# A change to a kernel

A Trainium2 kernel in Tile for eight cores. Each change is traced through the code before it is run; then its result is given, and at the end why.

## The inputs

From the reference program:

~~~python
D_MODEL = 1024
BATCH = 1
SEQ = 256
DEPTH = 1
N_BRANCH = 4
BRANCH_W = D_MODEL // 4
POOL_WINDOWS = (2, 4, 8, 16)
POOL_GROUPS = len(POOL_WINDOWS)
POOL_GW = BRANCH_W // POOL_GROUPS
SG_HEADS = 4
SG_CHUNK = 128
SG_HD = BRANCH_W // SG_HEADS
CONV_WIDTH = 31
ATT_HEADS = 4
ATT_HD = BRANCH_W // ATT_HEADS
ATT_BLOCK = 128
COL_SIZES = (
    BRANCH_W,
    2 * BRANCH_W,
    2 * BRANCH_W,
    BRANCH_W,
    BRANCH_W,
    BRANCH_W,
    ATT_HEADS,
    N_BRANCH * D_MODEL,
)
COL_TOTAL = int(sum(COL_SIZES))
COL_SPLITS = tuple(int(i) for i in np.cumsum(COL_SIZES)[:-1])
N_EXPERTS = 64
TOP_K = 6
N_GROUPS = 8
TOPK_GROUPS = 4
EXPERT_FF = 256
SHARED_FF = 256
ROUTE_SCALE = 2.5
MOE_CHUNK = 128
EPS = 1e-6
N_MOD = 6
kernel_name = "hybrid_pool_sgmlp_conformer_fox_moe_adaln"
_drawn_inputs = setup_float32
def setup_float32(seed: int = 0) -> dict:
    key = jax.random.key(0)
    ks = jax.random.split(key, 32)
    f32 = jnp.float32
    n = lambda i, shape: jax.random.normal(ks[i], shape, dtype=f32)
    L, D, E = DEPTH, D_MODEL, N_EXPERTS
    return {
        "x": n(0, (BATCH, SEQ, D)),
        "c": n(1, (BATCH, D)),
        "w_in": n(2, (L, D, COL_TOTAL)) * D ** -0.5,
        "b_f": 3.0 + 0.5 * n(3, (L, ATT_HEADS)),
        "pool_w": n(4, (L, POOL_GROUPS, POOL_GW, POOL_GW)) * POOL_GW ** -0.5,
        "pool_scale": 1.0 + 0.1 * n(5, (L, BRANCH_W)),
        "sg_ln_g": 1.0 + 0.1 * n(6, (L, BRANCH_W)),
        "sg_ln_b": 0.02 * n(7, (L, BRANCH_W)),
        "sg_w": n(8, (L, SG_HEADS, SG_CHUNK, SG_CHUNK)) * (0.5 * SG_CHUNK ** -0.5),
        "sg_b": 1.0 + 0.1 * n(9, (L, SG_HEADS, SG_CHUNK)),
        "conv_w": n(10, (L, CONV_WIDTH, BRANCH_W)) * CONV_WIDTH ** -0.5,
        "conv_b": 0.02 * n(11, (L, BRANCH_W)),
        "conv_ln_g": 1.0 + 0.1 * n(12, (L, BRANCH_W)),
        "conv_ln_b": 0.02 * n(13, (L, BRANCH_W)),
        "w_branch": n(14, (L, N_BRANCH, BRANCH_W, D)) * BRANCH_W ** -0.5,
        "w_out": n(15, (L, D, D)) * D ** -0.5,
        "mix_norm_g": 1.0 + 0.1 * n(16, (L, D)),
        "ffn_norm_g": 1.0 + 0.1 * n(17, (L, D)),
        "ada_w": n(18, (L, D, N_MOD * D)) * (0.5 * D ** -0.5),
        "ada_b": 0.02 * n(19, (L, N_MOD * D)),
        "router_w": n(20, (L, D, E)) * D ** -0.5,
        "router_bias": 0.01 * n(21, (L, E)),
        "exp_w1": n(22, (L, E, D, EXPERT_FF)) * D ** -0.5,
        "exp_w3": n(23, (L, E, D, EXPERT_FF)) * D ** -0.5,
        "exp_w2": n(24, (L, E, EXPERT_FF, D)) * EXPERT_FF ** -0.5,
        "shared_w1": n(25, (L, D, SHARED_FF)) * D ** -0.5,
        "shared_w3": n(26, (L, D, SHARED_FF)) * D ** -0.5,
        "shared_w2": n(27, (L, SHARED_FF, D)) * SHARED_FF ** -0.5,
        "final_norm_g": 1.0 + 0.1 * n(28, (D,)),
    }
def setup_float32(seed=0):
    import zlib
    import numpy as np
    out = dict(_drawn_inputs(seed))
    spreads = {}
    factors = {'sg_ln_g': 3.095, 'sg_ln_b': 26.535, 'conv_b': 3.527, 'conv_ln_b': 3.761}
    for name, (base, spread) in spreads.items():
        noise = np.random.default_rng([zlib.crc32(name.encode()), seed]).standard_normal(out[name].shape)
        drawn = base * np.exp(spread * noise) if base else spread * noise
        out[name] = __import__('jax').numpy.asarray(drawn.astype(out[name].dtype))
    for name, factor in factors.items():
        out[name] = (out[name] * factor).astype(out[name].dtype)
    return out
def setup_inputs():
    return {k: jnp.asarray(v).astype(jnp.bfloat16) for k, v in setup_float32(0).items()}
~~~

## The kernel

This version passes the check below. Parts that the changes do not touch are left out, as marked.

~~~python
from contextlib import ExitStack
import numpy as np
import ml_dtypes
import concourse.bass as bass
from concourse import mybir
A8 = ("core_a", "core_b", "hbm")
HEAD = ("core_a", "core_b")
BF = mybir.dt.bfloat16
F32 = mybir.dt.float32
ALU = mybir.AluOpType
AF = mybir.ActivationFunctionType
AX = mybir.AxisListType
EPS = 1e-6
CAP = 64
def input_shard_spec():
    return {
        "c": (None, A8),
        "ada_w": (None, A8, None),
        "sg_ln_g": (None, A8),
        "sg_ln_b": (None, A8),
        "sg_w": (None, HEAD, None, None),
        "sg_b": (None, HEAD, None),
# ... lines 23 to 34 left out
def _constants():
# ... lines 36 to 46 left out
    for g, w in enumerate((2, 4, 8, 16)):
        P = ((t[:, None] > t[None, :] - w) & (t[:, None] <= t[None, :])).astype(np.float64)
        P = P / np.minimum(t + 1, w)[None, :]
# ... lines 50 to 53 left out
def kernel(tc, ins, outs):
    nc = tc.nc
    out = outs[0]
    G = [list(range(8))]
# ... lines 58 to 62 left out
    V, S, T, P, D = nc.vector, nc.scalar, nc.tensor, nc.gpsimd, nc.sync
    stack = ExitStack()
    with tc.sbuf_pool(name="sb", bufs=1) as sb, \
            tc.tile_pool(name="ps", bufs=4, space=bass.MemoryType.PSUM) as pp:
        early = stack.enter_context(tc.sbuf_pool(name="early", bufs=1))
        cnt = [0, 0]
        def tile(shape, dt=F32, name=None):
            cnt[0] += 1
            return sb.tile(shape, dt, name=name or f"t{cnt[0]}")
        def etile(shape, dt=F32, name=None):
            cnt[0] += 1
            return early.tile(shape, dt, name=name or f"t{cnt[0]}")
        def psum(shape, dt=F32, tag=None):
            if tag is None:
                cnt[1] += 1
                tag = ("ps", "acc")[cnt[1] % 2]
            return pp.tile(shape, dt, tag=tag, name=tag)
        Wall = tile([128, 8, 6144], BF, "w_all")
        W13 = Wall[:, :, 0:4096].rearrange("p e (k m f) -> p e k m f", k=8, m=2)
        W2 = Wall[:, :, 4096:6144].rearrange("p e (k f) -> p e k f", k=2)
        room = [7 * 6144 + 6144]
        def wview(n):
            room[0] -= n
            e, o = divmod(room[0], 6144)
            if o + n > 6144:
                room[0] = (e + 1) * 6144 - n
                raise ValueError((e, o, n))
            return Wall[:, e, o:o + n]
# ... lines 91 to 97 left out
        S.dma_start(out=cact_in[:], in_=ins["c"].rearrange("a p -> p a"))
        S.activation(dummy[:], dummy[:], AF.Silu)
        x_sb = wview(2048).rearrange("p (a d) -> p a d", a=2)
        ada1 = wview(2048)
        xin = ins["x"][0].rearrange("(a p) d -> p a d", p=128)
        D.dma_start(out=x_sb[:, 0, :], in_=xin[:, 0, :])
        D.dma_start(out=x_sb[:, 1, :], in_=xin[:, 1, :])
        D.dma_start(out=ada1[:, 0:1024], in_=ins["ada_w"][0, :, 0:1024])
        D.dma_start(out=ada1[:, 1024:2048], in_=ins["ada_w"][0, :, 1024:2048])
# ... lines 107 to 112 left out
        S.dma_start(out=vrow[0:48, :], in_=ins["ada_b"][0].rearrange("(m j) -> m j", j=128))
        S.dma_start(out=vrow[48:56, :], in_=ins["mix_norm_g"][0].rearrange("(m j) -> m j", j=128))
        S.dma_start(out=vrow[56:64, :], in_=ins["ffn_norm_g"][0].rearrange("(m j) -> m j", j=128))
        S.dma_start(out=vrow[64:72, :], in_=ins["final_norm_g"].rearrange("(m j) -> m j", j=128))
# ... lines 117 to 120 left out
        with nc.allow_non_contiguous_dma(reason="one column"):
            D.dma_start(out=wT1[:, :, 96:97], in_=wi[:, :, bass.ds(hd + 2048, 1)])
        D.dma_start(out=wT1[:, :, 0:32], in_=wi[:, :, bass.ds(pid * 32 + 768, 32)])
        D.dma_start(out=wT1[:, :, 32:64], in_=wi[:, :, bass.ds(pid * 32 + 1024, 32)])
        D.dma_start(out=wT1[:, :, 64:96], in_=wi[:, :, bass.ds(pid * 32 + 256, 32)])
        D.dma_start(out=wTM[:, :, 0:32], in_=wi[:, :, bass.ds(pid * 32 + 512, 32)])
        D.dma_start(out=wTM[:, :, 32:64], in_=wi[:, :, bass.ds(pid * 32, 32)])
        D.dma_start(out=wTM[:, :, 64:96], in_=wi[:, :, bass.ds(pid * 32 + 1792, 32)])
        D.dma_start(out=wT2[:, :, 0:64], in_=wi[:, :, bass.ds(hd * 64 + 1280, 64)])
        D.dma_start(out=wT2[:, :, 64:128], in_=wi[:, :, bass.ds(hd * 64 + 1536, 64)])
        small = etile([32, 2], BF, "small")
        cbr = etile([1, 32], BF, "cbr")
        cwr = etile([31, 32], BF, "cwr")
        lngb = etile([128, 2, 2], BF, "lngb")
        bf_t = etile([1, 1], BF, "bf_t")
        sgw = etile([128, 128], BF, "sgw")
        sgb = etile([1, 128], BF, "sgb")
        pmat = etile([128, 384], BF, "pmat")
        pw = etile([64, 4, 64], BF, "pw")
        psc = etile([64, 4], BF, "psc")
        ident_f = etile([128, 128], F32, "ident_f")
        mhalf = tile([128, 2], F32, "mhalf")
        P.memset(mhalf[:], -0.5)
        def rsq(dst, src):
            P.tensor_tensor(dst, src, mhalf[:, 0:dst.shape[1]], ALU.pow)
        Ypad = etile([128, 292], BF, "Ypad")
        P.memset(Ypad[:], 0.0)
        zr = etile([1, 256], F32, "zr")
        P.memset(zr[:], 0.0)
        ones_f = tile([1, 128], F32, "ones_f")
        P.memset(ones_f[:], 1.0)
        cw4f = etile([128, 8], F32, "cw4f")
        P.memset(cw4f[:], 0.0)
        with nc.allow_non_contiguous_dma(reason="small vectors"):
            P.dma_start(out=sgw[:], in_=ins["sg_w"][0, 0])
            P.dma_start(out=cwr[:], in_=ins["conv_w"][0])
            P.dma_start(out=bf_t[:], in_=ins["b_f"][:, :])
            P.dma_start(out=cbr[:], in_=ins["conv_b"][:, :])
        wG = Wall[:, 5, 2048:6144].rearrange("p (k n c) -> p k n c", k=8, n=4)
        def load_gate(n):
            for k in range(0, 8, 4):
                D.dma_start(out=wG[:, k:k + 4, n, :], in_=wi[:, k:k + 4, bass.ds(pid * 128 + (2052 + 1024 * n), 128)])
        load_gate(0)
        load_gate(3)
        wb0 = etile([64, 4, 128], BF, "wb0")
        D.dma_start(out=wb0[:], in_=ins["w_branch"][0, 0].rearrange("(g c) d -> c g d", g=4))
        room[0] = 7 * 6144
        ada2 = wview(4096)
# ... lines 169 to 186 left out
        D.dma_start(out=sw2[:], in_=ins["shared_w2"][0])
        def load_pair(e0):
            for e in (e0, e0 + 1):
                for m, nm in enumerate(("exp_w1", "exp_w3")):
                    v = ins[nm][0, e].rearrange("(k p) f -> p k f", p=128)
                    for k in range(0, 8, 2):
                        D.dma_start(out=W13[:, e, k:k + 2, m, :], in_=v[:, k:k + 2])
            for h in range(2):
                for e in (e0, e0 + 1):
                    v = ins["exp_w2"][0, e].rearrange("(k p) f -> p k f", p=128)
                    for k in range(2):
                        D.dma_start(out=W2[:, e, k, 512 * h:512 * h + 512], in_=v[:, k, 512 * h:512 * h + 512])
# ... lines 199 to 215 left out
        ul_all = tile([128, 8, 130], F32, "ul_all")
        frecv = [tile([128, 8, 128], BF, f"frecv{t}") for t in range(2)]
        x3b_t = [tile([128, 130], mybir.dt.uint16, f"x3b{t}") for t in range(2)]
        x3all_t = [tile([128, 8, 130], mybir.dt.uint16, f"x3all{t}") for t in range(2)]
        x3b, x3all = [t[:].bitcast(BF) for t in x3b_t], [t[:].bitcast(BF) for t in x3all_t]
        man = ExitStack()
        shared = [e1_all, e1b_all, gv_all, *yall, mgT_all, x2all, ul_all, *frecv, *x3all_t]
        with tc.collective(replica_groups=G, shared_outs=[t[:] for t in shared], sems=15) as cc:
            def bcast(sem, o, i, **kw):
                inc = cc.remote_dma_broadcast_einops(o, i, remote_sem=cc.sems[sem], **kw)
                cc.wait_inc(cc.sems[sem], inc, acquire=[o])
            E = mybir.EngineType
            man.enter_context(tc.manual_schedule(engines={E.PE, E.Activation, E.DVE, E.Pool}))
            def warm(n, tag="acc"):
                ps = psum([128, 512], F32, tag)
                for i in range(n):
                    T.matmul(ps[:], ones_b[:], wz[:], start=True, stop=True)
            c_act = etile([128, 1], BF, "c_act")
            xss = etile([128, 2], F32, "xss")
            xn = wview(2048).rearrange("p (a d) -> p a d", a=2)
            xrs = etile([128, 2], F32, "xrs")
            S.activation(c_act[:], cact_in[:], AF.Silu)
            warm(8)
            S.activation(xn[:, 0, :], x_sb[:, 0, :], AF.Square, accum_out=xss[:, 0:1])
            V.scalar_tensor_tensor(xn[:, 1, :], x_sb[:, 1, :], 1.0, x_sb[:, 1, :], ALU.mult, ALU.mult,
                                   accum_out=xss[:, 1:2])
            V.tensor_scalar(xrs[:], xss[:], 1.0 / 1024, EPS, ALU.mult, ALU.add)
            rsq(xrs[:], xrs[:])
            e1p = psum([128, 16])
            for j in range(16):
                T.matmul(e1p[:, j:j + 1], ada1[:, 128 * j:128 * j + 128], c_act[:], start=True, stop=True)
            V.tensor_copy(e1_in[:], e1p[:])
            bcast(0, e1_all[:], e1_in[:], repeat="R p f -> S p R f")
            with nc.allow_non_contiguous_dma(reason="small vectors"):
                P.dma_start(out=sgb[:], in_=ins["sg_b"][0])
                P.dma_start(out=small[:, 0:1], in_=ins["sg_ln_g"].rearrange("a p -> p a"))
                P.dma_start(out=small[:, 1:2], in_=ins["sg_ln_b"].rearrange("a p -> p a"))
                P.dma_start(out=pmat[:], in_=pm_d[bass.ds(hd, 1), :, :].rearrange("a p f -> (a p) f"))
            with nc.allow_non_contiguous_dma(reason="small vectors"):
                P.dma_start(out=lngb[:, 0, :], in_=ins["conv_ln_g"][0].rearrange("(j q) -> q j", j=2))
                P.dma_start(out=lngb[:, 1, :], in_=ins["conv_ln_b"][0].rearrange("(j q) -> q j", j=2))
                P.dma_start(out=pw[:], in_=ins["pool_w"][0].rearrange("g c d -> c g d"))
                P.dma_start(out=psc[:], in_=ins["pool_scale"][0].rearrange("(g c) -> c g", g=4))
            for t in range(2):
                V.tensor_scalar(xn[:, t, :], x_sb[:, t, :], xrs[:, t:t + 1], None, ALU.mult)
            P.tensor_copy(ident_f[:], ident)
            vps = psum([128, 72], BF, "ps")
            T.transpose(vps[:], vrow[:], ident[0:72, 0:72])
            vcol = tile([128, 72], F32, "vcol")
            S.activation(vcol[:], vps[:], AF.Copy)
            xT = []
            for g in range(2):
                xT.append(psum([128, 4, 256], BF, "acc"))
            for t in range(2):
                for k in range(8):
                    T.transpose(xT[k // 4][:, k % 4, 128 * t:128 * t + 128], xn[:, t, 128 * k:128 * k + 128], ident)
            xo = tile([128, 2, 128], BF, "xo")
            V.tensor_copy(xo[:], x_sb[:, :, bass.ds(pid * 128, 128)])
            xop = psum([128, 256], BF, "ps")
            for t in range(2):
                T.transpose(xop[:, 128 * t:128 * t + 128], xo[:, t, :], ident)
            warm(3)
            m1 = etile([128, 16], F32, "m1")
            V.tensor_reduce(m1[:], e1_all[:].rearrange("p r f -> p f r"), AX.X, ALU.add)
            V.tensor_tensor(m1[:], m1[:], vcol[:, 0:16], ALU.add)
            A1 = etile([128, 8], F32, "A1")
            V.scalar_tensor_tensor(A1[:], m1[:, 8:16], 1.0, vcol[:, 48:56], ALU.add, ALU.mult)
            hT = [etile([128, 256], BF, f"hT{k}") for k in range(8)]
            for k in range(8):
                kk = (k % 2) * 4 + k // 2
                src = xT[kk // 4][:, kk % 4, :]
                if k % 2 == 0:
                    V.tensor_scalar(hT[kk][:], src, A1[:, kk:kk + 1], m1[:, kk:kk + 1], ALU.mult, ALU.add)
                else:
                    S.activation(hT[kk][:], src, AF.Identity, bias=m1[:, kk:kk + 1], scale=A1[:, kk:kk + 1])
            xTo = tile([128, 256], F32, "xTo")
            V.tensor_copy(xTo[:], xop[:])
            p1 = psum([128, 256], F32, "acc")
            tm = psum([128, 2, 96], F32, "ps")
            p2 = psum([128, 256], F32, "ps")
# ... lines 296 to 321 left out
            tg = etile([32, 256], F32, "tg")
            S.activation(tg[:], p1[32:64, :], AF.Tanh, scale=0.5)
            V.scalar_tensor_tensor(Ypad[96:128, 32:288], tg[:], 1.0, p1[0:32, :], ALU.add, ALU.mult)
            for jj in range(3):
                lag = 3 - jj
                V.tensor_copy(Ypad[32 * jj:32 * jj + 32, 32 + lag:288 + lag], Ypad[96:128, 32:288])
            fa = etile([1, 256], F32, "fa")
            S.activation(fa[:], p1[96:97, :], AF.Softplus, bias=bff[:], scale=-1.0)
            upl = etile([128, 2, 32], BF, "upl")
            vat = etile([128, 2, 32], BF, "vat")
# ... lines 332 to 337 left out
            ncum = etile([1, 256], F32, "ncum")
            co = psum([128, 2, 32], F32, "acc")
            for t in range(2):
                for i in range(8):
                    off = 32 - 4 * (7 - i) + 128 * t
                    T.matmul(co[:, t, :], Ypad[:, off:off + 128], sd[:, i, :], start=(i == 0), stop=False)
                T.matmul(co[:, t, :], ones_b[0:1, :], cbr[:], start=False, stop=True)
            V.tensor_scalar(qT[:], p2[0:64, :], 0.125, None, ALU.mult)
            V.tensor_copy(kT[:], p2[64:128, :])
# ... lines 347 to 354 left out
            warm(3)
            sp = psum([128, 128], F32, "acc")
            T.matmul(sp[:], qT[:, 0:128], kT[:, 0:128], start=True, stop=False)
            T.matmul(sp[:], ident, negm, start=False, stop=False)
            T.matmul(sp[:], ones_f[:], ncum[:, 0:128], start=False, stop=True)
            sp2 = psum([128, 256], F32, "acc")
            T.matmul(sp2[:], qT[:, 128:256], kT[:], start=True, stop=False)
            T.matmul(sp2[:, 128:256], ident, negm, start=False, stop=False)
            T.matmul(sp2[:], ones_f[:], ncum[:], start=False, stop=True)
            V.tensor_copy(upl[:], tm[:, :, 32:64])
            V.tensor_copy(vat[:], tm[:, :, 64:96])
# ... lines 366 to 368 left out
            sm = etile([128, 2], F32, "sm")
            V.tensor_reduce(mx[:, 0:1], sp[:], AX.X, ALU.max, negate=True)
            smf = etile([32, 2], F32, "smf")
            rs_sb = etile([32, 128], F32, "rs_sb")
            V.tensor_copy(smf[:], small[:])
            V.tensor_copy(rs_sb[:], r2[:])
            V.tensor_reduce(mx[:, 1:2], sp2[:], AX.X, ALU.max, negate=True)
            V.scalar_tensor_tensor(rs_sb[:], r1[:], smf[:, 1:2], rs_sb[:], ALU.mult, ALU.add)
            S.activation(pr[:, 0:128], sp[:], AF.Exp, bias=mx[:, 0:1], accum_out=sm[:, 0:1])
            S.activation(pr[:, 128:384], sp2[:], AF.Exp, bias=mx[:, 1:2], accum_out=sm[:, 1:2])
            S.activation(dummy[:], dummy[:], AF.Silu)
            po = psum([128, 256], F32, "ps")
            T.matmul(po[0:32, :], upl[:, 0, :], pmat[:, 0:256], start=True, stop=False)
            T.matmul(po[0:32, 128:256], upl[:, 1, :], pmat[:, 256:384], start=False, stop=True)
            wb0s = etile([64, 4, 128], BF, "wb0s")
            pwT = etile([64, 4, 64], BF, "pwT")
            P.tensor_tensor(wb0s[:], wb0[:], psc[:].unsqueeze(2).to_broadcast([64, 4, 128]), ALU.mult)
            pps = psum([64, 4, 64], BF, "ps")
            for g in range(4):
                T.transpose(pps[:, g, :], pw[:, g, :], ident[0:64, 0:64])
            def gate_mm(n):
                ps = psum([128, 256], F32, "ps")
                for k in range(8):
                    T.matmul(ps[:], wG[:, k, n, :], hT[k][:], start=(k == 0), stop=(k == 7))
                return ps
            tgt = {}
            def gate_act(n, ps):
                tgt[n] = etile([128, 256], BF, f"tgt{n}")
                S.activation(tgt[n][:], ps[:], AF.Tanh, scale=0.5)
            gp0 = gate_mm(0)
            S.activation(pwT[:], pps[:], AF.Copy)
            gate_act(0, gp0)
            V.reciprocal(sm[:], sm[:])
            V.tensor_scalar(prb[:, 0:128], pr[:, 0:128], sm[:, 0:1], None, ALU.mult)
            V.tensor_scalar(prb[:, 128:384], pr[:, 128:384], sm[:, 1:2], None, ALU.mult)
            sag = etile([128, 2, 2], F32, "sag")
            srs = etile([128, 2], F32, "srs")
            sst = etile([128, 2, 6], F32, "sst")
            cag = etile([128, 2, 2], F32, "cag")
            crs = etile([128, 2], F32, "crs")
            yn = etile([128, 2, 256], BF, "yn")
            cst_ = etile([128, 2, 6], F32, "cstat")
            tp = psum([128, 384], BF, "acc")
            for i in range(3):
                T.transpose(tp[:, 128 * i:128 * i + 128], prb[:, 128 * i:128 * i + 128], ident)
            gp3 = gate_mm(3)
            gate_act(3, gp3)
            for t in range(2):
                V.bn_stats(sst[:, t, :], gv_all[:, :, t, :])
            pT = etile([128, 384], BF, "pT")
            V.tensor_copy(pT[:], tp[:])
            V.tensor_copy(ysrc[0][:], po[0:32, :])
            bcast(2, yall[0][:], ysrc[0][:], repeat="R (p j) f -> S (R p) j f", sizes={"j": 2})
            for t in range(2):
                V.bn_aggr(sag[:, t, :], sst[:, t, :])
            V.tensor_scalar(srs[:], sag[:, :, 1], EPS, None, ALU.add)
            rsq(srs[:], srs[:])
            ao = psum([128, 256], F32, "acc")
            T.matmul(ao[0:32, :], vat[:, 0, :], pT[:, 0:256], start=True, stop=False)
            T.matmul(ao[0:32, 128:256], vat[:, 1, :], pT[:, 256:384], start=False, stop=True)
            for t in range(2):
                V.bn_stats(cst_[:, t, :], yall[2][:, :, t, :])
            V.tensor_copy(ysrc[3][:], ao[0:32, :])
            bcast(4, yall[3][:], ysrc[3][:], repeat="R (p j) f -> S (R p) j f", sizes={"j": 2})
            for t in range(2):
                V.bn_aggr(cag[:, t, :], cst_[:, t, :])
            V.tensor_scalar(crs[:], cag[:, :, 1], EPS, None, ALU.add)
            vh = etile([128, 2, 32], BF, "vh")
            for t in range(2):
                V.tensor_scalar(vh[:, t, :], gvs[:, t, :], sag[:, t, 0:1], srs[:, t:t + 1], ALU.subtract, ALU.mult)
            rsq(crs[:], crs[:])
            e2p = psum([128, 32], F32, "ps")
            for j in range(32):
                T.matmul(e2p[:, j:j + 1], ada2[:, 128 * j:128 * j + 128], c_act[:], start=True, stop=True)
            gp1 = gate_mm(1)
            so = psum([32, 256], F32, "acc")
            for t in range(2):
                T.matmul(so[:, 128 * t:128 * t + 128], vh[:, t, :], wsT[:], start=True, stop=True)
            S.activation(e1b_in[:], e2p[:], AF.Copy)
            bcast(5, e1b_all[:], e1b_in[:], repeat="R p f -> S p R f")
            gate_act(1, gp1)
            st_sb = etile([32, 2, 128], F32, "st_sb")
            V.scalar_tensor_tensor(st_sb[:], so[:].rearrange("c (t s) -> c t s", t=2), smf[:, 0:1],
                                   rs_sb[:].unsqueeze(1).to_broadcast([32, 2, 128]), ALU.mult, ALU.add)
            V.tensor_tensor(ysrc[1][:], st_sb[:].rearrange("c t s -> c (t s)"), ug[:], ALU.mult)
            bcast(3, yall[1][:], ysrc[1][:], repeat="R (p j) f -> S (R p) j f", sizes={"j": 2})
            fps = psum([128, 2, 128], F32, "ps")
            for g in range(4):
                for j in range(2):
                    T.matmul(fps[32 * g:32 * g + 32, j, :], pwT[:, g, j::2], wb0s[:, g, :], start=True, stop=True)
            wbf = etile([128, 2, 128], BF, "wbf")
            S.activation(wbf[:], fps[:], AF.Copy)
            gate_act(2, gate_mm(2))
            for t in range(2):
                V.tensor_scalar(yn[:, t, :].rearrange("p (r c) -> p r c", r=8), yall[2][:, :, t, :], cag[:, t, 0:1],
                                crs[:, t:t + 1], ALU.subtract, ALU.mult)
            lnf = etile([128, 2, 2], F32, "lnf")
            V.tensor_copy(lnf[:], lngb[:])
            prod = {}
            def branch(n):
                bp = psum([128, 256], F32, "acc")
                for j in range(2):
                    w = wbf[:, j, :] if n == 0 else wb[:, n - 1, j, :]
                    y = yln if n == 2 else yall[n]
                    T.matmul(bp[:], w, y[:, j, :], start=(j == 0), stop=(j == 1))
                prod[n] = etile([128, 256], F32, f"prod{n}")
                V.scalar_tensor_tensor(prod[n][:], tgt[n][:], 1.0, bp[:], ALU.add, ALU.mult)
            branch(0)
            branch(3)
            ynp = psum([128, 2, 256], BF, "acc")
            yln = etile([128, 2, 256], BF, "yln")
            for j in range(2):
                for t in range(2):
                    T.transpose(ynp[:, j, 128 * t:128 * t + 128], yn[:, t, 128 * j:128 * j + 128], ident)
            for j in range(2):
                S.activation(yln[:, j, :], ynp[:, j, :], AF.Silu, scale=lnf[:, 0, j:j + 1], bias=lnf[:, 1, j:j + 1])
            V.tensor_tensor(prod[0][:], prod[0][:], prod[3][:], ALU.add)
            branch(1)
            V.tensor_tensor(prod[0][:], prod[0][:], prod[1][:], ALU.add)
            branch(2)
            V.tensor_tensor(mgT[:], prod[0][:], prod[2][:], ALU.add)
            bcast(6, mgT_all[:].rearrange("q j f -> q (j f)") if False else mgT_all[:], mgT[:],
                  repeat="R (p j) f -> S (R p) j f", sizes={"j": 8})
            m2 = tile([128, 4, 8], F32, "m2")
            V.tensor_reduce(m2[:].rearrange("p a b -> p (a b)"), e1b_all[:].rearrange("p r f -> p f r"), AX.X, ALU.add)
            V.tensor_tensor(m2[:].rearrange("p a b -> p (a b)"), m2[:].rearrange("p a b -> p (a b)"), vcol[:, 16:48], ALU.add)
            A2 = tile([128, 8], F32, "A2")
# ... lines 496 to 505 left out
            GMF = tile([128, 3, 128], F32, "GMF")
# ... lines 507 to 509 left out
            wos = tile([128, 8, 128], BF, "wos")
            P.tensor_tensor(wos[:, 5:8], wo[:, 5:8], GMF[:, 0, :].unsqueeze(1).to_broadcast([128, 3, 128]), ALU.mult)
            V.tensor_tensor(wos[:, 0:5], wo[:, 0:5], GMF[:, 0, :].unsqueeze(1).to_broadcast([128, 5, 128]), ALU.mult)
            V.tensor_copy(own[:, 2:3], A2[:, bass.ds(pid, 1)])
            rwA = tile([128, 64], F32, "rwA")
            V.tensor_scalar(rwA[:], rw[:, bass.ds(pid, 1), :].rearrange("p a e -> p (a e)"), own[:, 2:3], None, ALU.mult)
            onef = tile([128, 1], F32, "onef")
            V.memset(onef[:], 1.0)
            rb5 = tile([128, 64], F32, "rb5")
            V.tensor_scalar(rb5[:], rbias[:], 0.5, None, ALU.add)
            warm(4)
            mtp = psum([128, 256], F32, "acc")
            for k in range(8):
                T.matmul(mtp[:], wos[:, k, :], mgT_all[:, k, :], start=(k == 0), stop=(k == 7))
            mxp = psum([128, 256], F32, "acc")
            def mx_mm(t):
                for k in range(8):
                    T.matmul(mxp[:, 128 * t:128 * t + 128], mgT_all[:, k, 128 * t:128 * t + 128], wos[:, k, :],
                             start=(k == 0), stop=(k == 7))
            mx_mm(0)
            x2T = tile([128, 256], F32, "x2T")
            V.tensor_tensor(x2T[:], mtp[:], xTo[:], ALU.add)
            xqT = tile([128, 256], F32, "xqT")
            S.activation(xqT[:], x2T[:], AF.Square)
            up = psum([128, 2, 65], F32, "ps")
            for t in range(2):
                T.matmul(up[:, t, 0:64], x2T[:, 128 * t:128 * t + 128], rwA[:], start=True, stop=True)
            for t in range(2):
                T.matmul(up[:, t, 64:65], xqT[:, 128 * t:128 * t + 128], onef[:], start=True, stop=True)
            V.tensor_copy(ul[:], up[:])
            bcast(8, ul_all[:], ul[:].rearrange("p t e -> p (t e)"), repeat="R p f -> S p R f")
            mx_mm(1)
            x2s = tile([128, 2, 128], F32, "x2s")
            V.tensor_tensor(x2s[:].rearrange("p a d -> p (a d)"), mxp[:], xo[:].rearrange("p a d -> p (a d)"), ALU.add)
            V.tensor_copy(x2b[:], x2s[:])
            bcast(7, x2all[:], x2b[:], repeat="R p t f -> S p R t f")
            xq = tile([128, 128], F32, "xq")
            c0p = psum([128, 64], F32, "ps")
            for k in range(8):
                T.matmul(c0p[:], B2[:, k:k + 1].to_broadcast([128, 128]), rwf[:, k, :], start=(k == 0), stop=(k == 7))
            c0 = tile([128, 64], F32, "c0")
            V.tensor_copy(c0[:], c0p[:])
            warm(6)
            us = tile([128, 2, 65], F32, "us")
            rs2 = tile([128, 2], F32, "rs2")
            ulv = ul_all[:].rearrange("p r (t e) -> p t e r", t=2)
            V.tensor_reduce(rs2[:], ulv[:, :, 64, :], AX.X, ALU.add)
            V.tensor_scalar(rs2[:], rs2[:], 1.0 / 1024, EPS, ALU.mult, ALU.add)
            rsq(rs2[:], rs2[:])
            dg = tile([128, 2, 128], BF, "dg")
            for t in range(2):
                P.tensor_scalar(dg[:, t], ident, rs2[:, t:t + 1], None, ALU.mult)
            V.tensor_reduce(us[:, :, 0:64], ulv[:, :, 0:64, :], AX.X, ALU.add)
            sc = tile([128, 2, 64], F32, "sc")
            for t in range(2):
                V.scalar_tensor_tensor(sc[:, t, :], us[:, t, 0:64], rs2[:, t:t + 1], c0[:], ALU.mult, ALU.add)
            S.activation(sc[:], sc[:], AF.Tanh, scale=0.5)
            x2n = tile([128, 2, 8, 128], BF, "x2n")
            P.tensor_scalar(x2n[:, 0], x2all[:, :, 0, :], rs2[:, 0:1], None, ALU.mult)
            warm(8)
            h2T = [tile([128, 256], BF, f"h2T{k}") for k in range(8)]
            def h2_part(ks):
                for k in ks:
                    ps = psum([128, 256], F32, "ps")
                    for t in range(2):
                        T.matmul(ps[:, 128 * t:128 * t + 128], x2all[:, k, t, :], dg[:, t], start=True, stop=True)
                    S.activation(h2T[k][:], ps[:], AF.Identity, bias=B2[:, k:k + 1], scale=A2[:, k:k + 1])
                    warm(1)
            h2_part(range(8))
            sel = tile([128, 2, 64], F32, "sel")
            V.scalar_tensor_tensor(sel[:], sc[:], 0.5, rb5[:].unsqueeze(1).to_broadcast([128, 2, 64]), ALU.mult, ALU.add)
            selg = sel[:].rearrange("p t (g e) -> p (t g) e", e=8)
# ... lines 582 to 612 left out
            T.matmul(pps[:, 0:8], tri_s, emb[:, 0, :], start=True, stop=True)
            T.matmul(pps[:, 8:16], ones_b[:], emb[:, 0, :], start=True, stop=False)
            T.matmul(pps[:, 8:16], tri_s, emb[:, 1, :], start=False, stop=True)
            T.matmul(pps[:, 16:24], ones_b[:], emb[:, 0, :], start=True, stop=False)
            T.matmul(pps[:, 16:24], ones_b[:], emb[:, 1, :], start=False, stop=True)
            cntf = tile([128, 8], F32, "cntf")
            S.activation(x2n[:, 1], x2all[:, :, 1, :], AF.Copy, scale=rs2[:, 1:2])
            warm(1)
            wsc = tile([128, 2, 64], F32, "wsc")
# ... lines 622 to 631 left out
            fsend = [late.tile([128, 8, 128], BF, name=f"fsend{t}") for t in range(2)]
            def build(n):
                S01 = late.tile([128, 2, n, CAP], BF, name=f"S01_{n}", tag=f"S01_{n}")
                for t in range(2):
                    V.tensor_tensor(S01[:, t], iota.unsqueeze(1).to_broadcast([128, n, CAP]),
                                    posm[:, t, :].unsqueeze(2).to_broadcast([128, n, CAP]), ALU.is_equal)
                return S01
            def selt(S01, n):
                SelG = late.tile([128, 2, n, CAP], BF, name=f"SelG_{n}", tag=f"SelG_{n}")
                SelT = late.tile([128, n // 2, 256], BF, name=f"SelT_{n}", tag=f"SelT_{n}")
                for t in range(2):
                    P.tensor_tensor(SelG[:, t], S01[:, t], gto[:, t, :].unsqueeze(2).to_broadcast([128, n, CAP]), ALU.mult)
                ps = psum([128, n // 2, 256], BF, "ps")
                for t in range(2):
                    for q in range(n // 2):
                        T.transpose(ps[:, q, 128 * t:128 * t + 128],
                                    SelG[:, t, 2 * q:2 * q + 2, :].rearrange("p e c -> p (e c)"), ident)
                V.tensor_copy(SelT[:], ps[:])
                return SelT
            def gather(Sel, n):
                X = []
                for k in range(8):
# ... lines 654 to 656 left out
                    xk = late.tile([128, n * CAP], BF, name=f"X{k}_{n}", tag=f"X{k}_{n}")
                    if k % 2 == 0:
                        V.tensor_scalar(xk[:], ps[:], A2[:, k:k + 1], B2[:, k:k + 1], ALU.mult, ALU.add)
                    else:
                        S.activation(xk[:], ps[:], AF.Identity, bias=B2[:, k:k + 1], scale=A2[:, k:k + 1])
                    X.append(xk)
                return X
            def ffn(q, X, parts=((0, 1),), between=None):
                ab = psum([128, 2, 2, 2, CAP], F32, "ps")
                th = wk.tile([128, 2, 128], F32, tag="th", name="th")
                hid = wk.tile([128, 2, 2, CAP], BF, tag="hid", name="hid")
# ... lines 668 to 681 left out
                return hid
            def down_h(q, hid, yb, h, split=False):
                o = 512 * h
                if split:
# ... lines 686 to 703 left out
            def down(q, hid):
                yb = wk.tile([128, 1024], BF, tag="yb", name="yb")
                for h in range(2):
                    down_h(q, hid, yb, h)
                return yb
            def combine(yb, ST, acc, last=False, order=((0, 0), (1, 0), (0, 1), (1, 1))):
                for t, h in order:
                    T.matmul(acc[t][h][:], ST[:, 128 * t:128 * t + 128], yb[:, 512 * h:512 * h + 512],
                             start=False, stop=last)
            S01 = build(8)
            sa = psum([128, 256], F32, "ps")
# ... lines 715 to 722 left out
            X = gather(S01, 8)
            for t in range(2):
                V.tensor_scalar(em[:, t, :], msel[:, t, :], etop[:, t, 5:6], None, ALU.is_ge)
            for t in range(2):
                V.scalar_tensor_tensor(wsc[:, t, :], sc[:, t, :], 1.0, em[:, t, :], ALU.add, ALU.mult,
                                       accum_out=wsum[:, t:t + 1])
            V.reciprocal(wsum[:], wsum[:])
            gto = tile([128, 2, 8], F32, "gto")
            for t in range(2):
                V.tensor_scalar(gto[:, t, :], wsc[:, t, bass.ds(pid * 8, 8)], wsum[:, t:t + 1], 2.5, ALU.mult, ALU.mult)
            hid0 = ffn(0, X)
            acc = [[psum([128, 512], F32, "acc") for _ in range(2)] for _ in range(2)]
            for t in range(2):
                for h in range(2):
                    T.matmul(acc[t][h][:], shb[:, 128 * t:128 * t + 128], sw2[:, 512 * h:512 * h + 512], start=True, stop=False)
            SelT = selt(S01, 8)
            hid1 = ffn(1, X)
            y0 = down(0, hid0)
            hid2 = ffn(2, X)
            combine(y0, SelT[:, 0], acc)
            y1 = down(1, hid1)
            uc = tile([128, 24], F32, "uc")
# ... lines 745 to 760 left out
            un = tile([128, 2], F32, "un")
            V.tensor_scalar(ub[:], us_[:], 0.5, None, ALU.is_ge, ALU.add, accum_out=un[:, 0:1])
            V.scalar_tensor_tensor(ub[:], us_[:], -9.0, ua[:], ALU.add, ALU.subtract)
            V.tensor_scalar(ub[:], ub[:], 0.0, None, ALU.max)
# ... lines 765 to 767 left out
            y2 = []
            def mid():
                combine(y1, SelT[:, 1], acc)
                y2.append(down(2, hid2))
            hid3 = ffn(3, X, parts=((0,), (1,)), between=mid)
            combine(y2[0], SelT[:, 2], acc)
            y3 = wk.tile([128, 1024], BF, tag="yb", name="yb")
            down_h(3, hid3, y3, 0, split=True)
            down_h(3, hid3, y3, 1, split=True)
            def unit(i):
                e = nc.values_load(cmi[0:1, bass.ds(i, 1)], engines=(E.PE, E.DVE), min_val=0, max_val=7)
                pc = late.tile([128, 2], F32, name="pc", tag="pc")
                V.tensor_scalar(pc[:].unsqueeze(2), posm[:, :, bass.ds(e, 1)], r64[:, bass.ds(i, 1)], None, ALU.subtract)
                Su, Gu = (late.tile([128, 2, CAP], BF, name=n, tag=n) for n in ("Su", "Gu"))
                for t in range(2):
                    V.tensor_scalar(Su[:, t], iota, pc[:, t:t + 1], None, ALU.is_equal)
                for t in range(2):
                    V.tensor_scalar(Gu[:, t], Su[:, t], gto[:, t, bass.ds(e, 1)], None, ALU.mult)
                Xu = late.tile([128, 8, CAP], BF, name="Xu", tag="Xu")
                for g in range(2):
                    ps = psum([128, 4, CAP], F32, "ps")
                    for kk in range(4):
                        for t in range(2):
                            T.matmul(ps[:, kk, :], x2n[:, t, 4 * g + kk, :], Su[:, t], start=(t == 0), stop=(t == 1))
                    for kk in range(4):
                        k = 4 * g + kk
                        if g == 0:
                            V.tensor_scalar(Xu[:, k, :], ps[:, kk, :], A2[:, k:k + 1], B2[:, k:k + 1], ALU.mult, ALU.add)
                        else:
                            S.activation(Xu[:, k, :], ps[:, kk, :], AF.Identity, bias=B2[:, k:k + 1], scale=A2[:, k:k + 1])
                pst = psum([64, 256], BF, "ps")
                for t in range(2):
                    T.transpose(pst[:, 128 * t:128 * t + 128], Gu[:, t, :], ident)
                STu = late.tile([64, 256], BF, name="STu", tag="STu")
                V.tensor_copy(STu[:], pst[:])
                ab = psum([64, 2, 256], F32, "ps")
                for k in range(8):
                    T.matmul(ab[:].rearrange("p m f -> p (m f)"), Xu[:, k, :],
                             W13[:, bass.ds(e, 1), k].rearrange("p a m f -> p (a m f)"), start=(k == 0), stop=(k == 7))
                thu = late.tile([64, 256], F32, name="thu", tag="thu")
                hb = late.tile([64, 256], BF, name="hb", tag="hb")
                S.activation(thu[:], ab[:, 0, :], AF.Silu)
                V.tensor_tensor(hb[:], thu[:], ab[:, 1, :], ALU.mult)
                hps = psum([128, 2, CAP], BF, "ps")
                for f in range(2):
                    T.transpose(hps[:, f, :], hb[:, 128 * f:128 * f + 128], ident[0:64, 0:64])
                hu = late.tile([128, 2, CAP], BF, name="hu", tag="hu")
                V.tensor_copy(hu[:], hps[:])
                yu = late.tile([64, 1024], BF, name="yu", tag="yu")
                for h in range(2):
                    yp = psum([64, 512], F32, "ps")
                    for f in range(2):
                        T.matmul(yp[:], hu[:, f, :], W2[:, bass.ds(e, 1), f, 512 * h:512 * h + 512].rearrange("p a f -> p (a f)"),
                                 start=(f == 0), stop=(f == 1))
                    if h == 0:
                        V.tensor_copy(yu[:, 0:512], yp[:])
                    else:
                        S.activation(yu[:, 512:1024], yp[:], AF.Copy)
                combine(yu, STu, acc)
            man.close()
            nu = nc.values_load(cmi[0:1, 24:25], min_val=0, max_val=24)
            with tc.If(nu > 0):
                unit(0)
                with tc.If(nu > 1):
                    with tc.For_i(1, nu, 1) as i:
                        unit(i)
            man.enter_context(tc.manual_schedule(engines={E.PE, E.Activation, E.DVE, E.Pool}))
            combine(y3, SelT[:, 3], acc, last=True, order=((0, 0), (1, 0), (0, 1), (1, 1)))
            def fview(t, h):
                return fsend[t][:, 4 * h:4 * h + 4, :]
            def evac(t, h, eng):
                a = acc[t][h][:].rearrange("p (r d) -> p r d", r=4)
                if eng is V:
                    V.tensor_copy(fview(t, h), a)
                else:
                    S.activation(fview(t, h), a, AF.Copy)
            evac(0, 0, V)
            evac(1, 0, S)
            warm(8, "ps")
            evac(0, 1, V)
            evac(1, 1, S)
            for t in range(2):
                bcast(9 + t, frecv[t][:], fsend[t][:], rearrange="R p S f -> S p R f")
            x3 = tile([128, 2, 128], F32, "x3")
            rs3 = tile([128, 2], F32, "rs3")
            fos = []
            for t in range(2):
                fo = psum([128, 128], F32, "ps")
                for r in range(8):
                    T.matmul(fo[:], ident, frecv[t][:, r, :], start=(r == 0), stop=(r == 7))
                fos.append(fo)
            for t in range(2):
                V.tensor_tensor(x3[:, t, :], fos[t][:], GMF[:, 1, :], ALU.mult)
                V.tensor_tensor(x3[:, t, :], x3[:, t, :], x2s[:, t, :], ALU.add)
                S.activation(xq[:], x3[:, t, :], AF.Square, accum_out=x3b[t][:, 128:130].bitcast(F32))
                P.tensor_tensor(x3b[t][:, 0:128], x3[:, t, :], GMF[:, 2, :], ALU.mult)
                bcast(11 + t, x3all_t[t][:], x3b_t[t][:], repeat="R p f -> S p R f")
            o = [late.tile([128, 8, 128], BF, name=f"o{t}") for t in range(2)]
            def ss3(t):
                V.tensor_reduce(rs3[:, t:t + 1], x3all[t][:, :, 128:130].bitcast(F32).rearrange("p r f -> p f r"), AX.X, ALU.add)
                V.tensor_scalar(rs3[:, t:t + 1], rs3[:, t:t + 1], 1.0 / 1024, EPS, ALU.mult, ALU.add)
                rsq(rs3[:, t:t + 1], rs3[:, t:t + 1])
            def store(t):
                for h in range(2):
                    ov, iv = o[t][:, 4 * h:4 * h + 4], x3all[t][:, 4 * h:4 * h + 4, 0:128]
                    V.tensor_scalar(ov, iv, rs3[:, t:t + 1], None, ALU.mult)
                    (D, S)[h].dma_start(out=out[0, 128 * t:128 * t + 128, 512 * h:512 * h + 512],
                                        in_=ov.rearrange("p r d -> p (r d)"))
            ss3(0)
            ss3(1)
            store(0)
            store(1)
            man.close()
        stack.close()
~~~

## The check

Each version is built for the chip and then run in the instruction-level simulator with its race detector on. The run must end, and the outputs must be finite and agree with the reference within bounds. A version can fail by a data race, a semaphore race, a deadlock, NaN or inf, wrong values, a read of memory that it has not written, or a refusal by the build. The simulator fills memory that was never written with NaN and refuses most reads of bytes that still belong to an earlier tile. Tile gives a tile its slot at its first write; tiles of one tag take their slots in the order in which the code first writes them, while other ready work may be reordered; a deadlock over slots is found when the kernel is built.

## Change 1, to the kernel above

~~~diff
--- before.py
+++ after.py
@@ -142,7 +142,7 @@
         mhalf = tile([128, 2], F32, "mhalf")
         P.memset(mhalf[:], -0.5)
         def rsq(dst, src):
-            P.tensor_tensor(dst, src, mhalf[:, 0:dst.shape[1]], ALU.pow)
+            P.scalar_tensor_tensor(dst, src, EPS, mhalf[:, 0:dst.shape[1]], ALU.add, ALU.pow)
         Ypad = etile([128, 292], BF, "Ypad")
         P.memset(Ypad[:], 0.0)
         zr = etile([1, 256], F32, "zr")
@@ -236,11 +236,10 @@
             xrs = etile([128, 2], F32, "xrs")
             S.activation(c_act[:], cact_in[:], AF.Silu)
             warm(8)
-            S.activation(xn[:, 0, :], x_sb[:, 0, :], AF.Square, accum_out=xss[:, 0:1])
-            V.scalar_tensor_tensor(xn[:, 1, :], x_sb[:, 1, :], 1.0, x_sb[:, 1, :], ALU.mult, ALU.mult,
+            S.activation(xn[:, 0, :], x_sb[:, 0, :], AF.Square, scale=1.0 / 32, accum_out=xss[:, 0:1])
+            V.scalar_tensor_tensor(xn[:, 1, :], x_sb[:, 1, :], 1.0 / 1024, x_sb[:, 1, :], ALU.mult, ALU.mult,
                                    accum_out=xss[:, 1:2])
-            V.tensor_scalar(xrs[:], xss[:], 1.0 / 1024, EPS, ALU.mult, ALU.add)
-            rsq(xrs[:], xrs[:])
+            rsq(xrs[:], xss[:])
             e1p = psum([128, 16])
             for j in range(16):
                 T.matmul(e1p[:, j:j + 1], ada1[:, 128 * j:128 * j + 128], c_act[:], start=True, stop=True)
@@ -421,8 +420,7 @@
             bcast(2, yall[0][:], ysrc[0][:], repeat="R (p j) f -> S (R p) j f", sizes={"j": 2})
             for t in range(2):
                 V.bn_aggr(sag[:, t, :], sst[:, t, :])
-            V.tensor_scalar(srs[:], sag[:, :, 1], EPS, None, ALU.add)
-            rsq(srs[:], srs[:])
+            rsq(srs[:], sag[:, :, 1])
             ao = psum([128, 256], F32, "acc")
             T.matmul(ao[0:32, :], vat[:, 0, :], pT[:, 0:256], start=True, stop=False)
             T.matmul(ao[0:32, 128:256], vat[:, 1, :], pT[:, 256:384], start=False, stop=True)
@@ -432,11 +430,10 @@
             bcast(4, yall[3][:], ysrc[3][:], repeat="R (p j) f -> S (R p) j f", sizes={"j": 2})
             for t in range(2):
                 V.bn_aggr(cag[:, t, :], cst_[:, t, :])
-            V.tensor_scalar(crs[:], cag[:, :, 1], EPS, None, ALU.add)
             vh = etile([128, 2, 32], BF, "vh")
             for t in range(2):
                 V.tensor_scalar(vh[:, t, :], gvs[:, t, :], sag[:, t, 0:1], srs[:, t:t + 1], ALU.subtract, ALU.mult)
-            rsq(crs[:], crs[:])
+            rsq(crs[:], cag[:, :, 1])
             e2p = psum([128, 32], F32, "ps")
             for j in range(32):
                 T.matmul(e2p[:, j:j + 1], ada2[:, 128 * j:128 * j + 128], c_act[:], start=True, stop=True)
@@ -530,7 +527,7 @@
             x2T = tile([128, 256], F32, "x2T")
             V.tensor_tensor(x2T[:], mtp[:], xTo[:], ALU.add)
             xqT = tile([128, 256], F32, "xqT")
-            S.activation(xqT[:], x2T[:], AF.Square)
+            S.activation(xqT[:], x2T[:], AF.Square, scale=1.0 / 32)
             up = psum([128, 2, 65], F32, "ps")
             for t in range(2):
                 T.matmul(up[:, t, 0:64], x2T[:, 128 * t:128 * t + 128], rwA[:], start=True, stop=True)
@@ -554,7 +551,6 @@
             rs2 = tile([128, 2], F32, "rs2")
             ulv = ul_all[:].rearrange("p r (t e) -> p t e r", t=2)
             V.tensor_reduce(rs2[:], ulv[:, :, 64, :], AX.X, ALU.add)
-            V.tensor_scalar(rs2[:], rs2[:], 1.0 / 1024, EPS, ALU.mult, ALU.add)
             rsq(rs2[:], rs2[:])
             dg = tile([128, 2, 128], BF, "dg")
             for t in range(2):
@@ -832,7 +828,7 @@
                     with tc.For_i(1, nu, 1) as i:
                         unit(i)
             man.enter_context(tc.manual_schedule(engines={E.PE, E.Activation, E.DVE, E.Pool}))
-            combine(y3, SelT[:, 3], acc, last=True, order=((0, 0), (1, 0), (0, 1), (1, 1)))
+            combine(y3, SelT[:, 3], acc, last=True, order=((0, 0), (0, 1), (1, 0), (1, 1)))
             def fview(t, h):
                 return fsend[t][:, 4 * h:4 * h + 4, :]
             def evac(t, h, eng):
@@ -841,11 +837,10 @@
                     V.tensor_copy(fview(t, h), a)
                 else:
                     S.activation(fview(t, h), a, AF.Copy)
-            evac(0, 0, V)
-            evac(1, 0, S)
             warm(8, "ps")
-            evac(0, 1, V)
-            evac(1, 1, S)
+            for t in range(2):
+                evac(t, 0, V)
+                evac(t, 1, S)
             for t in range(2):
                 bcast(9 + t, frecv[t][:], fsend[t][:], rearrange="R p S f -> S p R f")
             x3 = tile([128, 2, 128], F32, "x3")
@@ -859,13 +854,12 @@
             for t in range(2):
                 V.tensor_tensor(x3[:, t, :], fos[t][:], GMF[:, 1, :], ALU.mult)
                 V.tensor_tensor(x3[:, t, :], x3[:, t, :], x2s[:, t, :], ALU.add)
-                S.activation(xq[:], x3[:, t, :], AF.Square, accum_out=x3b[t][:, 128:130].bitcast(F32))
+                S.activation(xq[:], x3[:, t, :], AF.Square, scale=1.0 / 32, accum_out=x3b[t][:, 128:130].bitcast(F32))
                 P.tensor_tensor(x3b[t][:, 0:128], x3[:, t, :], GMF[:, 2, :], ALU.mult)
                 bcast(11 + t, x3all_t[t][:], x3b_t[t][:], repeat="R p f -> S p R f")
             o = [late.tile([128, 8, 128], BF, name=f"o{t}") for t in range(2)]
             def ss3(t):
                 V.tensor_reduce(rs3[:, t:t + 1], x3all[t][:, :, 128:130].bitcast(F32).rearrange("p r f -> p f r"), AX.X, ALU.add)
-                V.tensor_scalar(rs3[:, t:t + 1], rs3[:, t:t + 1], 1.0 / 1024, EPS, ALU.mult, ALU.add)
                 rsq(rs3[:, t:t + 1], rs3[:, t:t + 1])
             def store(t):
                 for h in range(2):
~~~

### Trace

**Step 1, the hunks.**
- a: `rsq` becomes `P.scalar_tensor_tensor(dst, src, EPS, mhalf[...], ALU.add, ALU.pow)` on GpSimd; it touches `dst`, `src` and `mhalf` [128, 2].
- b: both input square sums gain a factor (`scale=1.0 / 32` on ScalarE, `1.0 / 1024` on VectorE); the VectorE scaling into `xrs` goes and `rsq(xrs[:], xss[:])` reads `xss`.
- c: the VectorE add of EPS into `srs` goes; `rsq` reads `sag[:, :, 1]`.
- d: the same for `crs`, with `rsq` reading `cag[:, :, 1]`.
- e: `xqT` is squared with `scale=1.0 / 32`.
- f: the scaling of `rs2` goes.
- g: the last `combine` changes order to (0,0), (0,1), (1,0), (1,1).
- h: the evacuations move after `warm(8, "ps")`; VectorE takes half 0 and ScalarE half 1 of each token tile.
- i: the square sum in `x3b` is scaled, and the scaling of `rs3` goes. No semaphore index or tile shape changes.

**Step 2, arithmetic and operands of hunk a.** Elsewhere the code writes `V.scalar_tensor_tensor(out, in0, scalar, in1, op0, op1)`, as in `A1`, where (m1 + 1.0) * vcol is formed. With that order the new line gives (src + EPS) ** -0.5. The old path formed src/1024 + EPS, or variance + EPS, then the power. The two agree once src arrives as a mean or a variance.

Shapes: `xss`, `sag[:, :, 1]`, `cag[:, :, 1]` and `rs2` are [128, 2], so `mhalf[:, 0:2]` fits. `rs3[:, t:t + 1]` is [128, 1], so `mhalf[:, 0:1]` fits. `mhalf` is filled by `P.memset(mhalf[:], -0.5)` over both columns.

**Step 3, is the engine allowed these operands?** GpSimd has no PSUM port, by the Trainium skill's page on PSUM. `sag`, `cag` and `srs` are `etile`s; `rs2` and `rs3` are `tile`s; `xss` and `xrs` are `etile`s. Both pools are `sbuf_pool`, so every operand is SBUF. All are F32. The step of `sag[:, :, 1]` is 2 elements or 8 bytes, within a partition, and dim 0 still steps one row.

Whether the Pool queue accepts `scalar_tensor_tensor` with `ALU.pow` as its second operation is a separate question. The passing version shows `pow` on Pool through `tensor_tensor`, and `P.tensor_scalar` in `dg`, but no printed line uses this instruction there. The Trainium skill does not say which Pool opcodes take it. The point stays open and lowers the confidence.

**Step 4, hunk b.** ScalarE computes func(scale * in + bias), so Square with 1/32 gives x*x/1024, and `accum_out=xss[:, 0:1]` sums 1024 of these into the mean. For t = 1, (x * 1/1024) * x gives the same term, summed into `xss[:, 1:2]`. The accumulation uses fp32 results; the BF16 `xn` values are scratch, overwritten later by `V.tensor_scalar(xn[:, t, :], x_sb[:, t, :], xrs[:, t:t + 1], ...)`.

Is `xrs` written before that read? The old first writer was VectorE; now `rsq` writes both columns. Its inputs come from ScalarE and VectorE, its reader is VectorE. These are dependences through tiles, for which Tile emits the semaphores; the removed block took no hand-written wait with it.

**Step 5, hunk c.** `V.bn_aggr(sag[:, t, :], sst[:, t, :])` writes mean and variance for t = 0 and t = 1. The Pool then reads index 1 of both, and `srs` is entirely written. Its reader is `vh`: t = 0 takes `srs[:, 0:1]`, t = 1 takes `srs[:, 1:2]`, with `sag[:, t, 0:1]` still the mean. The Pool only reads `sag`, so VectorE reading it concurrently is harmless. A variance plus 1e-6 is positive, so the power yields no NaN here.

**Step 6, hunk d.** `bn_aggr` fills `cag` before the two `vh` instructions. `rsq(crs[:], cag[:, :, 1])` stands after them in the code and needs none of their output. `crs` is read in `yn` with `crs[:, t:t + 1]`, later in the code. No value of `crs` is read in between, so the missing VectorE write leaves no hole.

**Step 7, hunks e and f.** `xqT` now holds squares over 1024. `T.matmul(up[:, t, 64:65], xqT[...], onef[:])` sums 128 features; `ul` carries column 64 to every core; `tensor_reduce` over eight senders adds the remaining features. The total is the mean over 1024. `x2T` is unscaled, so columns 0 to 63, the router sums, stay as before. `us` takes only `0:64`. Then `rsq(rs2[:], rs2[:])` adds EPS in place, element by element, on identical input and output addresses; no element is read by another's computation.

**Step 8, is a second EPS added somewhere?** Printed callers of `rsq` are `xrs`, `srs`, `crs`, `rs2` and `rs3`; every one loses its former EPS. A caller in the omitted lines, if any, is not guessed at.

**Step 9, hunk g.** Each of the four accumulators gets one matmul with `start=False` and `stop=True`. Each [128, 512] F32 tile is 2048 bytes, one bank, so exchanging (0,1) and (1,0) touches no other group's written bits. Operands `ST[:, 128t...]` and `yb[:, 512h...]` follow the same t and h.

**Step 10, hunk h.** Does `warm` before the evacuations create a cycle? Its tile has tag `ps`, while evacuation reads tag `acc`; the eight matmuls wait for no evacuation. On PE the order combine, warm, later `fo` is unchanged. Then VectorE evacuates (0,0), ScalarE (0,1), VectorE (1,0), ScalarE (1,1). Concurrent reads are in different accumulator tiles, hence different banks; the skill's collision rule concerns one bank and quadrant.

`fview(t, h)` selects blocks 0–3 or 4–7: all eight of `fsend[0]` and of `fsend[1]` are written before their broadcasts in the code. The broadcast of `fsend[0]` has two writing engines, as before. Sems 9 and 10 are untouched.

**Step 11, hunk i.** For t = 0 then 1, Square with 1/32 accumulates 128 scaled squares into 4 bytes at `x3b[t][:, 128:130]`. The Pool writes columns 0–127, which are disjoint. The broadcast and the eight-way reduce give the full mean in `rs3[:, t:t + 1]`, and `rsq` adds EPS in place. `store` multiplies by it afterwards. The gain product still uses unscaled `x3`, so the output scale is preserved.

**Step 12, Pool neighbours.** Could one Pool instruction read another core's partitions? The skill's GpSimd page warns that cores are unordered between consecutive Pool instructions. Each `rsq` reads the same partitions it writes, and `dg` reads `rs2` on matching partitions. `mhalf` likewise stays within each core's sixteen. These are dependences through tiles, for which Tile emits the semaphores.

**Step 13, forecast.** The scale factors close exactly, each removed EPS reappears inside `rsq`, and no bank, slot or semaphore obtains a new conflict. The riskiest new access is Pool reading `sag[:, :, 1]` directly, closed by the two `bn_aggr` writes before it. The remaining risk is a build refusal of the new Pool instruction with `pow`, which no printed line decides. A pass is forecast, with that refusal as the leading alternative.

Verdict before the run: it passes the check (chance of passing: 60 in 100).

### Result

The version was refused by the build.

~~~text
ValueError: I-294: Engine Pool is invalid for TensorScalarPtr instruction. Must be DVE. A scalar_tensor_tensor runs only on the Vector engine (DVE), and the compiler refuses the program. Use nc.vector.scalar_tensor_tensor
~~~

## Trying a fix

The message refuses scalar_tensor_tensor, there called TensorScalarPtr, on engine Pool and allows it only on DVE. Step 3 left that open. The line is `P.scalar_tensor_tensor(dst, src, EPS, mhalf[:, 0:dst.shape[1]], ALU.add, ALU.pow)` in `rsq`, the only printed use of it on `P`; the five printed callers all pass through it. `I-294` is the name of the refused instruction. A repair has to supply (src + EPS) ** -0.5, since the callers no longer add EPS. Two instructions in `rsq` do so: a `P.tensor_scalar` for the add, a call that `dg` already makes on Pool, then the old `P.tensor_tensor` power in place. Moving the line to `V` would put the power on an engine where no printed line shows `ALU.pow`, and would lengthen VectorE's stream.

~~~diff
--- before.py
+++ after.py
@@ -143,5 +143,6 @@
         P.memset(mhalf[:], -0.5)
         def rsq(dst, src):
-            P.scalar_tensor_tensor(dst, src, EPS, mhalf[:, 0:dst.shape[1]], ALU.add, ALU.pow)
+            P.tensor_scalar(dst, src, EPS, None, ALU.add)
+            P.tensor_tensor(dst, dst, mhalf[:, 0:dst.shape[1]], ALU.pow)
         Ypad = etile([128, 292], BF, "Ypad")
         P.memset(Ypad[:], 0.0)
~~~

Both calls have forms seen on Pool in the passing version, apart from the immediate EPS with `ALU.add`. The second reads what the first wrote on the same partitions, and Tile tracks `dst` between them. No tile, slot or semaphore index is added. The build stopped early, so a fault in the evacuation order or the scaled sums could still be hidden, though the arithmetic of steps 4, 7 and 11 holds. A pass is likely. Chance of passing: 89 in 100.

The patched version passed the check.

The run confirms that the build accepts the two-instruction `rsq` and that the whole version passes the check; it was not run on a chip. The patch cures the fault and keeps the rest of the change. It gives up the single Pool instruction per call: the power now follows an add into `dst`. The new `combine` order and the moved evacuations passed only together with everything else, so no run proves them singly. Only the printed callers of `rsq` are known to have dropped their own EPS; whether a left-out line calls it too is not shown.

## Why change 1 failed

The deciding rule comes from the build's message: a `scalar_tensor_tensor` runs only on the Vector engine, whatever its shapes, memory, operations or values. It does not say which caller was reached, and every call of `rsq` emits the same form. Before the change, the EPS additions ran on `V` and the helper issued only a `P.tensor_tensor` with `ALU.pow`, which the build accepts.

On a chip. The build refuses this version, so no program exists and nothing reaches a chip.

The trace in hindsight. The forecast in step 13 is what proved false. Step 3 asked the deciding question, whether Pool accepts the instruction, and rightly left it open ("The point stays open and lowers the confidence"), but step 13 still forecast a pass.

Two smaller statements are also false, though neither bears on the refusal. Step 10 says that the broadcast of `fsend[0]` has two writing engines "as before", but before the change VectorE alone wrote `fsend[0]` and ScalarE alone wrote `fsend[1]`. Item h of step 1 says that the evacuations move after `warm(8, "ps")`, but only those of half 0 move, since those of half 1 already stood after it.

The printed code leaned the other way: every printed `scalar_tensor_tensor` of the passing kernel is on `V`, while its printed Pool compute uses `memset`, `tensor_copy`, `tensor_tensor` and `tensor_scalar`. That contrast does not prove the rule, but it was reason enough to weigh the refusal more heavily.

The recounted numbers stand: 1/32 squared is 1/1024, each accumulator tile is 2048 bytes, and column 64 sums 128 features on each of eight cores. The patched version keeps the scale factors, the reordered `combine` and the moved evacuations, and passes. Step 12 notes that each core keeps its own partitions and leaves the Pool ordering to Tile's semaphores; no run isolates that.

To carry over. When a change issues an instruction on an engine that has not used it before, check that the build allows it there: `scalar_tensor_tensor` is allowed only on the Vector engine.
